# A change to a kernel

A Trainium2 kernel in raw Bass. Each change is traced through the code before it is run; then its result is given, and at the end why.

## The inputs

From the reference program:

~~~python
D_MODEL = 1024
BATCH = 1
SEQ = 512
DEPTH = 1
GRID_W = 64
CTX_LEN = 256
MIX_W = D_MODEL
NA_HEADS = 8
NA_HEAD_DIM = 64
NA_W = NA_HEADS * NA_HEAD_DIM
NA_KH = 8
NA_KW = 16
SGU_GROUPS = 8
SGU_W = MIX_W - NA_W
SGU_GROUP_DIM = SGU_W // SGU_GROUPS
SGU_CHUNK = 128
IN_COLS = 3 * NA_W + 2 * SGU_W
N_GROUPS = 4
EXPERTS_PER_GROUP = 4
N_EXPERTS = N_GROUPS * EXPERTS_PER_GROUP
TOP_K = 2
D_EXPERT = D_MODEL // 2
N_MOD = 6
EPS = 1e-6
DEPTH_2 = 2
D_MIX = D_MODEL
D_CONV = D_MIX // 4
D_LRU = D_MIX // 4
D_ATTN = D_MIX // 2
CONV_KERNEL = 31
LRU_HEADS = 4
LRU_HEAD_DIM = D_LRU // LRU_HEADS
LRU_CONV = 4
LRU_C = 8.0
HEAD_DIM = 64
N_Q_HEADS = D_ATTN // HEAD_DIM
N_KV_HEADS = 2
GQA_REP = N_Q_HEADS // N_KV_HEADS
KV_DIM = N_KV_HEADS * HEAD_DIM
WINDOW = 128
BLOCK = 128
REL_BUCKETS = 32
REL_MAX_DIST = 128
D_FF = 2816
ALPHA = (2.0 * DEPTH_2) ** 0.25
BETA = (8.0 * DEPTH_2) ** -0.25
LN_EPS = 1e-5
D_IN = 2 * D_CONV + 2 * D_LRU + D_ATTN + 2 * KV_DIM
def setup_inputs(seed=0):
    out = dict(first_inputs(seed))
    for name, value in second_inputs(seed + 1).items():
        if name != "x":
            out[name + "_2"] = value
    return out
def setup_inputs(seed=0):
    import zlib
    import numpy as np
    out = dict(_drawn_inputs(seed))
    spreads = {}
    factors = {'q_gain': 8.0,
     'k_gain': 8.0,
     'rpb': 8.0,
     'sgu_ln': 200.0,
     'sgu_b': 200.0,
     'out_gain': 16.587,
     'rg_b': 200.0,
     're_b': 200.0,
     'conv_dw_b_2': 8.0,
     'conv_ln_g_2': 3.138,
     'conv_ln_b_2': 8.0,
     'lru_conv_b_2': 3.857,
     'lru_ba_2': 64.0,
     'lru_bx_2': 31.638,
     'attn_sinks_2': 23.436,
     'rg_w': 2.889,
     're_w': 3.533,
     'w1': 2.746,
     'rel_bias_2': 2.782}
    for name, (base, spread) in spreads.items():
        noise = np.random.default_rng([zlib.crc32(name.encode()), seed]).standard_normal(out[name].shape)
        drawn = base * np.exp(spread * noise) if base else spread * noise
        out[name] = __import__('jax').numpy.asarray(drawn.astype(out[name].dtype))
    for name, factor in factors.items():
        out[name] = (out[name] * factor).astype(out[name].dtype)
    return out
~~~

## The kernel

This version passes the check below. Parts that the changes do not touch are left out, as marked.

~~~python
import concourse.bass as bass
from concourse import mybir
from contextlib import ExitStack
import numpy as np
import math
f32 = mybir.dt.float32
f32r = mybir.dt.float32r
ALU = mybir.AluOpType
ACT = mybir.ActivationFunctionType
AX = mybir.AxisListType
ds = bass.ds
P = 128
SEQ = 512
D = 1024
KC = D // P
TB = SEQ // P
HALF = 512
LAYERS = 2
D_FF = 2816
FC = D_FF // P
# ... lines 21 to 29 left out
CONV_K = 31
LRU_K = 4
LRU_C = 8.0
QH = 8
BAND = 2 * P
NEG = -1e30
REL_BUCKETS = 32
REL_MAX_DIST = 128
DIST = 3 * P
CTX = 256
CB_ = CTX // P
EPS = 1e-6
NCOL = 5
NB_ROWS = 8
GRID = 64
KW = 16
RP = 2 * GRID - 1
NDR = 15
WCOLS = 32
QCOLS = 16
WIN = NB_ROWS * WCOLS
W_FROM = [0, 8, 24, 32]
W_KIND = [0, 1, 1, 2]
GROUPS, EPG, EXPERTS = 4, 4, 16
D_EXP = 512
MAX_BLOCKS = 23
N_WIN = 4 * 7
ADA_WHOLE = KC // 2
N_FIRST = N_WIN + 8
class Tile:
    def __init__(self, at, pairs=0):
        self.at, self.pairs, self.slot = at, pairs, at % 2
    def plus(self, n):
        return self.at + n + 2 * self.pairs
    def loads(self):
        return 16 * (self.at // 2 + 1) + 16 * self.pairs
class DistanceRows:
    def __init__(self, nc, room, sem, A, PS):
        self.nc, self.A, self.PS = nc, A, PS
        self.rows = nc.dram_tensor("dist_rows", [QH, P, DIST], f32, kind="Internal").ap()
# ... lines 70 to 72 left out
        self.loaded, self.widened, self.product, self.ready, self.stored = [sem("dist_" + n) for n in ("loaded", "widened", "product", "ready", "stored")]
    def loads(self, sp):
        sp.dma_start(self.bucket_hot, self.A["bucket_hot"]).then_inc(self.loaded, 16)
        sp.dma_start(self.relb, self.A["rel_bias_2"]).then_inc(self.loaded, 16)
        sp.dma_start(self.mask, self.A["distance_mask"]).then_inc(self.loaded, 16)
# ... lines 78 to 94 left out
def shared(nc, ctx):
    S = Shared()
    sb = lambda n, shape, dt=f32: ctx.enter_context(nc.sbuf_tensor(n, shape, dt))
    sem = lambda n: ctx.enter_context(nc.semaphore(n))
    S.xtok = sb("xtok", [P, TB, D])
    S.xT_hi = sb("xT_hi", [P, KC, SEQ], f32r)
    S.xT_lo = sb("xT_lo", [P, KC, SEQ], f32r)
    S.raw = sb("w_raw", [P, 4, D])
    S.whi = sb("w_part_hi", [P, 2, D], f32r)
    S.wlo = sb("w_part_lo", [P, 2, D], f32r)
    S.ident = sb("identity", [P, P])
    S.PS = ctx.enter_context(nc.psum_tensor("PS", [P, 8, 512], f32))
    S.w_loaded = [sem("w_loaded0"), sem("w_loaded1")]
    S.w_hi, S.w_lo, S.w_used = sem("w_hi_ready"), sem("w_lo_ready"), sem("w_used")
    return S
def first_block(nc, ctx0, S, A, stop=None):
    xtok, xT_hi, xT_lo, raw, whi, wlo, ident, PS = S.xtok, S.xT_hi, S.xT_lo, S.raw, S.whi, S.wlo, S.ident, S.PS
    w_loaded, w_hi, w_lo, w_used = S.w_loaded, S.w_hi, S.w_lo, S.w_used
    ctx = ctx0.enter_context(ExitStack())
    own_sems = []
    def sem(n):
        own_sems.append(nc.alloc_semaphore(n))
        return own_sems[-1]
    def sb(c, n, shape, dt=f32):
        return c.enter_context(nc.sbuf_tensor(n, shape, dt))
# ... lines 120 to 123 left out
    def split_hi(t):
        nc.scalar.wait_ge(w_loaded[t.slot], t.loads())
        if t.plus(-1) > 0:
            nc.scalar.wait_ge(w_used, t.plus(-1))
        nc.scalar.activation(whi[:, t.slot, :], raw[:, t.slot, :], ACT.Copy).then_inc(w_hi, 1)
    def split_lo(t):
        nc.vector.wait_ge(w_hi, t.plus(1))
        nc.vector.tensor_tensor(wlo[:, t.slot, :], raw[:, t.slot, :], whi[:, t.slot, :].bitcast(f32), ALU.subtract).then_inc(w_lo, 1)
    def product(out, a, a_at, b, b_at, first, last):
        nc.tensor.matmul(out, a[0][a_at], b[0][b_at], start=first, stop=False)
        nc.tensor.matmul(out, a[0][a_at], b[1][b_at], start=False, stop=False)
        return nc.tensor.matmul(out, a[1][a_at], b[0][b_at], start=False, stop=last)
    W = (whi, wlo)
    XT = (xT_hi, xT_lo)
    ga_row = sb(ctx, "ga_row", [P, D])
    modT = sb(ctx, "modT", [P, 2, KC, 2])
    eps6 = sb(ctx, "eps6", [P, 1])
    ssum = sb(ctx, "sum_of_squares", [P, 8])
    tmp = sb(ctx, "evac_tmp1", [P, 2, SEQ])
    out_gT = sb(ctx, "out_gainT", [P, KC])
    v_rows = nc.dram_tensor("v_rows", [SEQ, HALF], f32, kind="Internal").ap()
    ys = nc.dram_tensor("expert_rows", [MAX_BLOCKS * P, D], f32, kind="Internal").ap()
    xs_rows = nc.dram_tensor("slot_rows", [(MAX_BLOCKS + 1) * P, D], f32, kind="Internal").ap()
    s_in, s_c, s_cb, s_scb = sem("x_loaded"), sem("c_loaded"), sem("c_silu"), sem("c_bcast")
    ADA_LOADS = ((0, 4), (4, 8), (8, 12), (12, 14), (14, 16))
    s_aw = [sem(f"ada_w{k}") for k in range(len(ADA_LOADS))]
    s_brow, s_x = sem("ada_bias_rows"), sem("x_in")
    s_cl, a_hi, a_lo, a_used = sem("c_parts"), sem("ada_hi"), sem("ada_lo"), sem("ada_used")
    s_rows, s_wide, s_out, s_xn = sem("ada_rows"), sem("ada_spread"), sem("ada_out"), sem("x_normed")
# ... lines 153 to 163 left out
    late_rows = nc.dram_tensor("late_rows", [4, D], f32, kind="Internal").ap()
# ... lines 165 to 174 left out
    with nc.Block() as block:
        @block.sync
        def _(sp):
            sp.dma_start(c2[:, :, :], A["cT"]).then_inc(s_c, 16)
            for i, (q0, q1) in enumerate(ADA_LOADS):
                if i == 1:
                    sp.dma_start(xtok[:, :, :], A["x"][0].rearrange("(b p) d -> p b d", p=P)).then_inc(s_x, 16)
                sec, k0 = q0 // KC, q0 % KC
                sp.dma_start(wada[:, q0:q1, :], A["w_ada"][0, k0 * P:(k0 + q1 - q0) * P, sec * D:(sec + 1) * D].rearrange("(k p) n -> p k n", p=P)).then_inc(s_aw[i], 16)
            for n in range(2):
                w_in_tile(sp, n)
            sp.dma_start(xn[:, TB:, :], A["ctx"][0].rearrange("(b p) d -> p b d", p=P)).then_inc(s_ctx, 16)
        @block.gpsimd
        def _(pool):
            nc.gpsimd.memset(sc4[:, :, 2:4], 0.0)
            nc.gpsimd.memset(eps6[:, :], EPS)
            pool.drain().then_inc(s_rps, 1)
# ... lines 192 to 228 left out
        def _(dve):
            V = nc.vector
            def section_out(n):
                dve.wait_ge(s_wide, n + 1)
                src = PS[:, rows_bank[n], 0:2 * KC].rearrange("p (c v) -> p c v", v=2)
# ... lines 234 to 284 left out
    ug = sb(keep, "u_gelu", [P, TB, HALF])
    vs = sb(keep, "vs_tok", [P, TB, HALF])
# ... lines 287 to 291 left out
    sqb = raw[:, 2:4, :].rearrange("p a n -> p (a n)").rearrange("p (b n) -> p b n", n=HALF)
# ... lines 293 to 301 left out
    HC = (hc_hi, hc_lo)
    def chunk(i):
        kc, of_ctx = i % KC, i // KC
        src = PS[:, 4 + kc // 2, kc % 2 * CTX:(kc % 2 + 1) * CTX] if of_ctx else PS[:, kc, :]
        parts = (hc_hi[:, kc, :], hc_lo[:, kc, :]) if of_ctx else (xT_hi[:, kc, :], xT_lo[:, kc, :])
        return src, modT[:, 0, kc, of_ctx:of_ctx + 1], modT[:, 1, kc, of_ctx:of_ctx + 1], parts, tmp[:, kc % 2, 0:src.shape[-1]]
    def modulate_act(act, i):
        src, b, s, (hi, _), full = chunk(i)
# ... lines 310 to 315 left out
        nc.scalar.activation(hi, src, ACT.Identity, bias=b, scale=s).then_inc(hi1, 1)
    def modulate_dve(dve, i):
        src, b, s, (hi, lo), full = chunk(i)
# ... lines 319 to 328 left out
    late = ((3, 0.0), (4, 1.0), (5, 0.0), (2, 0.0))
# ... lines 330 to 348 left out
    with nc.Block() as block:
# ... lines 350 to 389 left out
        def _(pe):
# ... lines 391 to 394 left out
            for n in range(N_WIN):
                g, kp = n // 4, n % 4
# ... lines 397 to 412 left out
                src, nb = (XT, TB) if g < NCOL else (HC, CB_)
# ... lines 414 to 474 left out
        def _(dve):
# ... lines 476 to 503 left out
            def vs_norm(step):
# ... lines 505 to 508 left out
                if step == 1:
# ... lines 510 to 512 left out
                    V.tensor_copy(ssum[:, 0:TB], sqb[:, 1, 0:2 * TB].rearrange("p (b v) -> p b v", v=2)[:, :, 1]).then_inc(lnv, 1)
# ... lines 514 to 523 left out
            def late_sum(p):
# ... lines 525 to 534 left out
                if kc == KC - 1:
                    dve.drain().then_inc(s_rows, 1)
            def late_row(n):
                s = LATE_TURN[n]
                dve.wait_ge(s_wide, 2 + s + 1)
                dve.wait_ge(s_brow, 32 + 16 * len(late))
                V.scalar_tensor_tensor(late_sums[s % 2][late_on(s), 0:D], PS[late_on(s), late_banks(n), :].rearrange("p a n -> p (a n)"), late[s][1], late_bias[late_on(s), :], ALU.add, ALU.add)
                dve.drain().then_inc(s_out, 1)
            for g in range(7):
                for kp in range(4):
# ... lines 545 to 560 left out
                    if g == 5:
                        dve.wait_ge(ev_a, kp + 1)
# ... lines 563 to 583 left out
    S.distance_rows = DistanceRows(nc, raw, sem, A, PS)
    PAIRS_ = 2 * 8
    prob = k_tok[:, 0:4, :].rearrange("p (s i) n -> p s i n", i=2)
    pT = sqb.rearrange("p (s i) (j q) -> p s i j q", i=2, q=P)
    ona = q_tok
# ... lines 589 to 591 left out
    MERGE_ROWS = [2, 3, 0, 1]
    s_vp = sem("v_windows_odd")
    def value_rows(queue, b):
        for j in range(2):
            src = bass.AP(v_rows.tensor, (4 * j * GRID + W_FROM[b]) * HALF, [[GRID * HALF, 4], [HALF, WCOLS], [1, HALF]])
            queue.dma_start(v_win[b][:, j * HALF:(j + 1) * HALF], src).then_inc((s_vw, s_vp)[b // 2], 16)
# ... lines 598 to 603 stand in the diff
            nc.gpsimd.memset(zero[:, :], 0.0).then_inc(s_own, 1)
            pool.drain()
            for c in range(4):
                pool.wait_ge(ev_a, 4 + c + 1)
                for p in range(2):
# ... lines 609 to 619 left out
            nc.gpsimd.memset(vs[:, 0:2, :], 0.0).then_inc(s_z, 1)
            pool.wait_ge(s_vp, 16 * 4)
        @block.sync
        def _(sp):
            S.distance_rows.loads(sp)
            for b in range(2):
                value_rows(sp, b)
            sp.dma_start(ga_row[:, :], late_rows[3, :].partition_broadcast(P)).then_inc(s_lst, 16)
            S.distance_rows.stores(sp)
            for n in range(2):
                w_out_tile(sp, n)
            sp.wait_ge(s_z, 1)
            sp.dma_start(ys[MIN_BLOCKS * P:, :].rearrange("(j p) d -> p j d", p=P),
                         vs[:, 0:2, :].rearrange("p a n -> p (a n)").unsqueeze(1).to_broadcast([P, MAX_BLOCKS - MIN_BLOCKS, D])).then_inc(s_zd, 16)
            sp.wait_ge(s_zd, 16)
            sp.wait_ge(s_lst, 80)
# ... lines 636 to 705 left out
        def _(act):
# ... lines 707 to 722 left out
            for u in range(PAIRS_):
# ... lines 724 to 728 left out
                nc.scalar.activation(pT[:, u % 2, 0, :, :].rearrange("p j q -> p (j q)"), PS[:, 4, :], ACT.Copy).then_inc(a_pt, 1)
# ... lines 730 to 732 left out
                if u == TB:
                    act.drain()
                    nc.scalar.activation(ssum[:, 0:TB], ssum[:, 0:TB], ACT.Sqrt, bias=eps6[:, 0:1], scale=1.0 / HALF).then_inc(sgr, 1)
        @block.vector
        def _(dve):
# ... lines 738 to 758 left out
            def finish(u):
                h = u // 2
                dve.wait_ge(a_o, u + 1)
                at = u % 2 * 2
                V.tensor_tensor(ona[:, at:at + 2, h * HD:(h + 1) * HD], PS[:, 6 + u % 2, 0:2 * P].rearrange("p (b d) -> p b d", d=P)[:, :, h % 2 * HD:(h % 2 + 1) * HD],
                                dn[:, u % 4, :].unsqueeze(2).to_broadcast([P, 2, HD]), ALU.mult).then_inc(a_oo, 1)
# ... lines 765 to 784 left out
            for u in range(PAIRS_):
# ... lines 786 to 792 left out
                if u == TB + 1:
                    dve.wait_ge(sgr, 1)
                    V.reciprocal(ssum[:, 0:TB], ssum[:, 0:TB])
                if TB + 2 <= u < 2 * TB + 2:
                    b = u - TB - 2
                    V.tensor_scalar(ug[:, b, :], ug[:, b, :], ssum[:, b:b + 1], None, ALU.mult)
            finish(PAIRS_ - 1)
# ... lines 800 to 930 stand in the diff
    keep.close()
    under.close()
    if stop == "attn":
        ctx.close()
        return
    moe = ExitStack()
    hf = sb(moe, "h_ffn", [P, TB, D])
# ... lines 938 to 943 left out
    late = sb(moe, "late_constants", [P, 32])
    RAW, PART, FIRST, NT = 12, 6, 8, 12
# ... lines 946 to 952 left out
    def load_up(sp, s, e, n):
        src = A["w1" if n < 4 else "w3"][0, e, n % 4 * 2 * P:(n % 4 + 1) * 2 * P, :].rearrange("a (p k) n -> p (a k) n", p=P)
        sp.dma_start(e_raw(s).rearrange("p (a n) -> p a n", n=D_EXP), src).then_inc(e_ld[s % RAW], 16)
    def load_down(sp, s, e, k):
        src = A["w2"][0, e, k * P:(k + 1) * P, :].rearrange("a (k p) n -> p (a k) n", p=P)
        sp.dma_start(e_raw(s).rearrange("p (a n) -> p a n", n=D), src).then_inc(e_ld[s % RAW], 16)
    xs_tok = sb(moe, "slot_tokens", [P, D])
# ... lines 960 to 965 left out
    e_hi, e_lo, e_used, e_sc, e_xs, e_xt, e_xh, e_xl, e_sl, e_hd, e_tr, e_hh, e_hl, e_y, e_st, e_all = [
        sem("ex_" + n) for n in ("hi", "lo", "used", "rows_scattered", "rows_loaded", "rows_tr", "rows_hi", "rows_lo", "silu", "hid", "tr",
                                 "hT_hi", "hT_lo", "y", "store", "all_stored")]
    e_half, e_half_hi, e_half_lo = [sem("ex_first_half_" + n) for n in ("tr", "hi", "lo")]
    class At:
        def __init__(self, j, n, back=0, turns=None):
# ... lines 972 to 978 left out
            self.loads = turns * 16 + 16 * (self.slot // RAW + 1)
    def tail(engine):
        near, last = [engine.value_load(plan[0:1, at:at + 1], min_val=EXPERTS - 2, max_val=MAX_BLOCKS) for at in (26, 25)]
        return lambda n: At(None, n, turns=near), lambda n: At(None, n, turns=last), last
    def wait_lo(engine, t):
        engine.wait_ge(e_lo, t.done)
    def expert_lo(t):
        nc.vector.wait_ge(e_hi, t.done)
        nc.vector.tensor_tensor(e_wlo(t.slot), e_raw(t.slot), e_whi(t.slot).bitcast(f32), ALU.subtract).then_inc(e_lo, 1)
# ... lines 988 to 993 stand in the diff
    hfT = sb(rt, "hfT", [P, KC, SEQ])
    hf_hi, hf_lo = sb(rt, "h_ffn_hi", [P, TB, D], f32r), sb(rt, "h_ffn_lo", [P, TB, D], f32r)
    in_first = sb(rt, "first_slots_hot", [P, TB, P], f32r)
    rw = sb(rt, "router_w", [P, KC, 20])
    rbT = sb(rt, "router_b", [20, 1])
    lower = sb(rt, "before", [P, P])
# ... lines 1000 to 1002 left out
    lgT = sb(rt, "logitsT", [20, SEQ])
    SETS = TB * (1 + GROUPS)
    r80 = sb(rt, "r80", [P, 6, SETS, 4])
    top = sb(rt, "set_tops", [P, 4, SETS])
# ... lines 1007 to 1010 left out
    jk = sb(rt, "slot_constants", [P, 2, 16])
    over = sb(rt, "over", [P, 16, 3])
    jmore = sb(rt, "block_constants", [P, 2, 24])
    bj = sb(rt, "by_block", [P, 24, 16])
    bjf = sb(rt, "by_block_sum", [P, 32])
# ... lines 1016 to 1026 stand in the diff
        sp.wait_ge(q_n, TB)
        for n in range(FIRST - 2, FIRST):
# ... lines 1029 to 1034 stand in the diff
        pool.drain().then_inc(q_x, 1)
        pool.wait_ge(q_slots, 1)
# ... lines 1037 to 1054 stand in the diff
        nc.scalar.activation(r1[:, 2, :], r1[:, 1, :], ACT.Exp).then_inc(q_e2, 1)
        nc.scalar.activation(r80[:, 5, 0:TB, :], r80[:, 4, 0:TB, :], ACT.Exp).then_inc(q_e2, 1)
        for n in range(3, PART):
            expert_hi(n)
        for h in range(2):
# ... lines 1060 to 1080 stand in the diff
        nc.tensor.matmul(PS[:, 4, 0:TB * 16], ones[:, :], masks, start=True, stop=True)
        nc.tensor.matmul(PS[:, 5, 0:TB * 16], lower[:, :], masks, start=True, stop=True).then_inc(q_rk, 1)
        pe.wait_ge(q_hh, TB)
        pe.wait_ge(q_slots, 2)
        def chosen(hot, bank, h):
            for b in range(TB):
                for part in (hf_hi, hf_lo):
                    last = nc.tensor.matmul(PS[:, bank + h, :], hot[:, b, :], part[:, b, h * HALF:(h + 1) * HALF], start=b == 0 and part is hf_hi, stop=b == TB - 1 and part is hf_lo)
            return last
# ... lines 1090 to 1113 stand in the diff
        TS(jmore[:, 0, :], jrow[:, 0:24], -float(EXPERTS), None, ALU.add)
        STT(jmore[:, 1, :], jrow[:, 0:24], float(EXPERTS), jrow[:, 0:24], ALU.is_lt, ALU.mult)
        for b in range(TB):
            dve.wait_ge(q_hh, b + 1)
            TT(hf_lo[:, b, :], hf[:, b, :], hf_hi[:, b, :].bitcast(f32), ALU.subtract)
        four = lambda a: a.unsqueeze(2).to_broadcast([P, SETS, 4])
        lg, hot_1, hot_2, work = [r80[:, k, :, :] for k in range(4)]
        top_1, top_2, gap, which = [top[:, k, :] for k in range(4)]
        def first_max(src, best, hot):
            V.tensor_reduce(best, src, AX.X, ALU.max)
            dr()
            TT(work, src, four(best), ALU.is_equal)
            dr()
            TT(work, work, first4[:, :].unsqueeze(1).to_broadcast([P, SETS, 4]), ALU.mult)
            dr()
            V.tensor_reduce(which, work, AX.X, ALU.max)
            dr()
            TT(hot, work, four(which), ALU.is_equal)
# ... lines 1132 to 1138 stand in the diff
        V.tensor_copy(r16[:, 3, :, :].rearrange("p b (g e) -> p b g e", e=4), hot_g.unsqueeze(3).to_broadcast([P, TB, 4, 4]))
        STT(r80[:, 4, :, :], hot_1, NEG, lg, ALU.mult, ALU.add)
        dr()
        first_max(r80[:, 4, :, :], top_2, hot_2)
        for k, hot in ((0, hot_1), (1, hot_2)):
            TT(r16[:, k, :, :], of_group(hot)[:, :, 4:20], r16[:, 3, :, :], ALU.mult)
        TT(gap, top_2, top_1, ALU.subtract)
        dr()
        TT(r16[:, 2, :, :], r16[:, 0, :, :], r16[:, 1, :, :], ALU.add)
        dr().then_inc(q_m, 1)
        by_set = lambda t: t.rearrange("p (b s) -> p b s", b=TB)
        TT(r80[:, 5, 0:TB, :], by_set(gap)[:, :, 1:5], hot_g, ALU.mult)
        TT(r80[:, 4, 0:TB, :], of_group(lg)[:, :, 0:4], by_set(top_1)[:, :, 0:1].to_broadcast([P, TB, 4]), ALU.subtract).then_inc(q_e1, 1)
# ... lines 1152 to 1155 left out
        earlier = r16[:, 4, :, :]
# ... lines 1157 to 1187 left out
        TT(in_first[:, :, :], jrow[:, :].unsqueeze(1).to_broadcast([P, TB, P]), r1[:, 0, :].unsqueeze(2).to_broadcast([P, TB, P]), ALU.is_equal).then_inc(q_slots, 1)
# ... lines 1189 to 1202 left out
        for at, more in ((24, 0), (25, 1), (26, 2)):
# ... lines 1204 to 1224 left out
        TT(gates[:, 1, :], gates[:, 0, :], r1[:, 2, :], ALU.mult).then_inc(q_gates, 1)
        dve.wait_ge(q_in, 2)
        TT(in_first[:, :, :], jrow[:, :].unsqueeze(1).to_broadcast([P, TB, P]), late[:, 24:28].unsqueeze(2).to_broadcast([P, TB, P]), ALU.is_equal).then_inc(q_in2, 1)
# ... lines 1228 to 1244 left out
    def experts_sp(sp, first_tile):
        router_sp(sp)
        def rows(j):
            sp.dma_start(xs_tok[:, :], xs_rows[ds(j * P, P), :]).then_inc(e_xs, 16)
        for n in range(RAW - FIRST, FIRST):
            wait_lo(sp, At(0, n - RAW + FIRST))
# ... lines 1251 to 1302 left out
    def experts_pe(pe):
        router_pe(pe)
        def rows_T(n, more):
            rows = yb if isinstance(n, int) and n == 2 else xs_tok
# ... lines 1307 to 1377 left out
    def experts_act(act):
# ... lines 1379 to 1382 left out
        def hi(t):
# ... lines 1384 to 1387 left out
        def rows_hi(n):
            act.wait_ge(e_xt, n)
            nc.scalar.activation(xs_hi[:, :, :].rearrange("p k n -> p (k n)"), PS[:, 0:2, :].rearrange("p a n -> p (a n)"), ACT.Copy).then_inc(e_xh, 1)
# ... lines 1391 to 1408 left out
        def turn(j, first):
            hi(At(j, 0))
            hi(At(j, 1))
            if first:
                silu(1, At(0, 3))
                for n in range(2, 5):
                    hi(At(j, n))
            act.wait_ge(e_used, At(j, 7, 1).done)
            rows_hi(j + 1)
            for n in range(5 if first else 2, 7):
                hi(At(j, n))
            hidden_hi(j)
            for n in range(7, 10):
                hi(At(j, n))
            if not first:
                send(j - 1)
            silu(j + 1, At(j, 3))
            hi(At(j, 10))
            hi(At(j, 11))
# ... lines 1428 to 1437 left out
    def experts_dve(dve):
        router_dve(dve)
        V = nc.vector
        lo = expert_lo
# ... lines 1442 to 1468 left out
        def turn(j, first):
            for n in range(5 if first else 2):
                lo(At(j, n))
            hidden(j, At(j, 7, 1))
            rows_lo(j + 1)
            for n in range(5 if first else 2, 7):
                lo(At(j, n))
            hidden_lo(j)
            if not first:
                rows_out(j - 1, At(j, 11, 1).done)
            for n in range(7, 12):
                lo(At(j, n))
# ... lines 1481 to 1491 left out
    S.ys, S.slot_i, S.gates, S.g_last, S.gf_row = ys, late_slot_i, gates, late[:, 4:8], gf_row
    S.e_used, S.in_lastT, S.in_lastT_ready, S.last_rows, S.gates_set = e_used, in_lastT, l_hotT, (sl, hid), q_gates
    S.experts_sp, S.experts_pool, S.experts_pe, S.experts_act, S.experts_dve = experts_sp, experts_pool, experts_pe, experts_act, experts_dve
# ... lines 1495 to 1499 left out
    S.finish_first = finish
# ... lines 1501 to 1507 left out
CUT = SEQ // 2
class Part:
    def __init__(self, n, hi, lo, used, free, first=0, turns=0):
        self.n, self.hi, self.lo = n, hi, lo
        self.made = n + 1 + 4 * turns
        self.room = n - 3 + 4 * turns
        self.loads = 16 * (n // 4 + 1) + 16 * turns
        self.used, self.first = used + 4 * turns, first
        self.free = free + 4 * turns if free else None
def second_block(nc, ctx, S, A, out):
    xtok, xT_hi, xT_lo, ident, PS = S.xtok, S.xT_hi, S.xT_lo, S.ident, S.PS
    whi, wlo = S.whi, S.wlo
    def sem(n):
        return ctx.enter_context(nc.semaphore(n))
    def sb(c, n, shape, dt=f32):
        return c.enter_context(nc.sbuf_tensor(n, shape, dt))
    flat = lambda t: t.rearrange("p a n -> p (a n)")
    raw = [S.raw[:, k, :] for k in range(4)]
    w_loaded = [sem(f"w2_loaded{k}") for k in range(4)]
    w_hi, w_lo, w_used = sem("w2_hi_ready"), sem("w2_lo_ready"), sem("w2_used")
# ... lines 1528 to 1531 left out
    def split_hi(t):
        nc.scalar.wait_ge(w_loaded[t.n % 4], t.loads)
        if t.free is not None:
            nc.scalar.wait_ge(w_used, t.free)
        nc.scalar.activation(t.hi, raw[t.n % 4], ACT.Copy).then_inc(w_hi, 1)
    def split_lo(t):
        nc.vector.wait_ge(w_hi, t.made)
        nc.vector.tensor_tensor(t.lo, raw[t.n % 4], t.hi.bitcast(f32), ALU.subtract).then_inc(w_lo, 1)
    def product(out, a, a_at, b, b_at, first, last):
        nc.tensor.matmul(out, a[0][a_at], b[0][b_at], start=first, stop=False, skip_group_check=True)
        nc.tensor.matmul(out, a[0][a_at], b[1][b_at], start=False, stop=False, skip_group_check=True)
        return nc.tensor.matmul(out, a[1][a_at], b[0][b_at], start=False, stop=last, skip_group_check=True)
    XT = (xT_hi, xT_lo)
# ... lines 1545 to 1547 left out
    FIRST = [0, 66, 88, 154, 220, 242]
# ... lines 1549 to 1556 left out
    def ffn_tile(s, k, h=None, tail=None, turns=0):
# ... lines 1558 to 1560 left out
        if k < 2 * UP_HEAD:
            at = FC - 12 + 2 * (k - 2)
# ... lines 1563 to 1590 left out
    def down_src(l, j, n):
        half, kp = n // (FC // 2), n % (FC // 2)
# ... lines 1593 to 1597 left out
    MOUT_ORDER = [2, 3, 0, 1]
    def mout_src(l, n):
        half, kp = n // 4, MOUT_ORDER[n % 4]
# ... lines 1601 to 1621 left out
    def sums(b, h):
        at = xtok[:, b, h * HALF:(h + 1) * HALF]
# ... lines 1624 to 1639 left out
    def ln_finish_dve(dve, s, half, rows_done=None):
        at = slice(2 * half, 2 * half + 2)
# ... lines 1642 to 1655 left out
    def transposes(pe, s, half):
        if s:
            pe.wait_ge(ln_done, 2 * (s - 1) + half + 1)
        else:
            pe.wait_ge(rows_in, 2 * half + 2)
        for kc in (0, 4, 1, 5, 2, 6, 3, 7):
            for i in range(2):
                last = nc.tensor.transpose(turned(half, kc)[0][:, i * P:(i + 1) * P], xtok[:, 2 * half + i, kc * P:(kc + 1) * P], ident[:, :])
            last.then_inc(tr_done, 1)
    def turn_act(act, s, half, kc):
        src, cols = turned(half, kc)
# ... lines 1667 to 1672 left out
        src, cols = turned(half, kc)
# ... lines 1674 to 1721 left out
                def _(pool):
                    if s == 0:
                        S.experts_pool(pool)
                        for b in range(TB):
                            for k in range(2):
                                nc.gpsimd.indirect_dma_start(out=y_rows[2 * b + k], out_offset=None, in_=S.ys[:, :], in_offset=bass.IndirectOffsetOnAxis(ap=S.slot_i[:, k * TB + b:k * TB + b + 1], axis=0)).then_inc(y_in[b], 16)
                        nc.gpsimd.memset(eps[:, :], LN_EPS)
                        nc.gpsimd.memset(ones_ch[:, :], 1.0 / 256.0)
                        pool.drain().then_inc(consts_set, 1)
# ... lines 1731 to 2032 left out
                def _(sp):
                    sp.dma_start(small[:, :, 0:42], A["mix_small_2"][l]).then_inc(m["small_loaded"], 16)
                    sp.dma_start(sink_l[:, :], A["attn_sinks_2"][l, :].partition_broadcast(P)).then_inc(m["small_loaded"], 16)
                    for n in (4, 5):
                        load_tile(sp, T(n), mix_src(l, n))
                    sp.dma_start(bias_tab[:, :, :], S.distance_rows.table()).then_inc(m["table_in"], 16)
                    sp.wait_ge(m["pads_set"], l + 1)
                    for ch in range(2):
                        for hh in range(2):
                            for dst, src in ((gate_a, "lru_wa_2"), (gate_x, "lru_wx_2")):
                                sp.dma_start(dst[hh * HD:(hh + 1) * HD, ch, hh * HD:(hh + 1) * HD], A[src][l, 2 * ch + hh]).then_inc(m["gates_loaded"], 16)
                    for n in range(6, N_MIN):
                        load_tile(sp, T(n), mix_src(l, n))
                    norm_rows(sp, s)
                @block.gpsimd
                def _(pool):
                    nc.gpsimd.memset(glu[:, :, 0:CONV_K - 1], 0.0)
                    nc.gpsimd.memset(gate_a[:, :, :], 0.0)
                    nc.gpsimd.memset(gate_x[:, :, :], 0.0)
                    nc.gpsimd.memset(xb[:, :, 0:LRU_K - 1], 0.0)
                    pool.drain()
                    for p in range(2):
                        nc.gpsimd.memset(k_lo[own[1 - p], p, :].bitcast(f32), 0.0)
                    pool.drain().then_inc(m["pads_set"], 1)
# ... lines 2057 to 2276 left out
                def _(sp):
                    for n in range(4):
                        load_tile(sp, Unplaced(TO(0).n + n), mout_src(l, n))
                @block.gpsimd
                def _(pool):
                    nc.gpsimd.tensor_tensor(xc[:, :, :], xc[:, :, :], i_g[:, :, :], ALU.mult).then_inc(m["gated_in"], 1)
# ... lines 2283 to 2429 left out
                def _(sp):
                    for n in range(4, N_MOUT):
                        load_tile(sp, TO(n), mout_src(l, n))
                    ahead.load(sp)
# ... lines 2434 to 2526 left out
    at = np.arange(3 * P)
# ... lines 2528 to 2553 left out
    rows = np.full((8, NDR, RP + 1), NEG, np.float32)
    rows[:, :, GRID - KW:GRID + KW - 1] = g("rpb")[0]
    qr, qc, kr, kc = np.ogrid[0:NB_ROWS, 0:QCOLS, 0:NB_ROWS, 0:WCOLS]
# ... lines 2557 to 2559 left out
        at = np.where((col >= start) & (col < start + KW), GRID - 1 + col - QCOLS * b - qc, RP)
# ... lines 2561 to 2571 left out
    rows = [g("conv_dw_w_2")] + [g(n)[:, None] for n in ("conv_dw_b_2", "conv_ln_g_2", "conv_ln_b_2")] + [g("lru_conv_w_2")] + [
        g(n)[:, None] for n in ("lru_conv_b_2", "lru_ba_2", "lru_bx_2", "lru_lambda_2")]
# ... lines 2574 to 2576 left out
def build(nc, A, out):
    with ExitStack() as ctx:
        S = shared(nc, ctx)
# ... lines 2580 to 2592 left out
~~~

## The check

Each version is built for the chip and then run in the instruction-level simulator with its race detector on. The run must end, and the outputs must be finite and agree with the reference within bounds. A version can fail by a data race, a semaphore race, a deadlock, NaN or inf, wrong values, a read of memory that it has not written, or a refusal by the build. The simulator fills memory that was never written with NaN and refuses most reads of bytes that still belong to an earlier tile.

## Change 1, to the kernel above

~~~diff
--- before.py
+++ after.py
@@ -598,6 +598,10 @@
     def w_out_tile(sp, n):
         half, kp = n // 4, MERGE_ROWS[n % 4]
         load_tile(sp, Tile(N_WIN + n), A["w_out"][0, kp * 2 * P:(kp + 1) * 2 * P, half * HALF:(half + 1) * HALF].rearrange("(k p) n -> p k n", p=P))
+    spent = [s_c, s_cb, s_scb, s_brow, s_x, s_cl, a_hi, a_lo, a_used, s_wide, s_out]
+    nc.clear_and_free_semaphores(spent)
+    for old in spent:
+        own_sems.remove(old)
     with nc.Block() as block:
         @block.gpsimd
         def _(pool):
@@ -800,131 +804,173 @@
     s_sr, tr5, hi5, rd5 = [sem("mrg_" + n) for n in ("root", "tr", "hi", "ready")]
     s_late_in = sem("late_rows_loaded")
     s_n, s_rows, s_sum = sem("mrg_norm"), sem("mrg_rows_out"), sem("mrg_rows_summed")
+    ROW_ORDER = [(0, 0), (1, 0), (0, 1), (2, 0), (1, 1), (3, 0), (2, 1), (3, 1)]
     MERGE_ORDER = [4, 5, 6, 7, 0, 1, 2, 3]
     s_z2, s_xsz = sem("zeros_set_again"), sem("slots_cleared")
-    spent = [s_c, s_cb, s_scb, s_brow, s_x, s_cl, a_hi, a_lo, a_used, s_wide, s_out]
-    nc.clear_and_free_semaphores(spent)
-    for old in spent:
-        own_sems.remove(old)
-    with nc.Block() as block:
-        @block.gpsimd
-        def _(pool):
-            nc.gpsimd.memset(sqb[:, 0:2, :], 0.0).then_inc(s_z2, 1)
-            pool.wait_ge(s_z2, 1)
-            pool.dma_start(xs_rows.rearrange("(j p) d -> p j d", p=P),
-                           sqb[:, 0:2, :].rearrange("p a n -> p (a n)").unsqueeze(1).to_broadcast([P, MAX_BLOCKS + 1, D])).then_inc(s_xsz, 16)
-            pool.wait_ge(s_xsz, 16)
-        @block.sync
-        def _(sp):
-            for n in range(2, 8):
-                w_out_tile(sp, n)
-            for k, row in enumerate((1, 0)):
-                sp.wait_ge(w_lo, N_WIN + 7 + k)
-                sp.dma_start(raw[:, k, :], late_rows[row, :].partition_broadcast(P)).then_inc(s_late_in, 16)
-            sp.wait_ge(s_late_in, 32)
-        @block.scalar
-        def _(act):
-            def turn(i):
-                kc = MERGE_ORDER[i]
-                act.wait_ge(tr5, i + 1)
-                if i % 2 == 0:
-                    if i:
-                        act.wait_ge(rd5, i - 1)
-                    nc.scalar.activation(tmp[:, 0, :], PS[:, 4 + i % 4, :], ACT.Copy, scale=out_gT[:, kc:kc + 1])
-                nc.scalar.activation(xT_hi[:, kc, :], PS[:, 4 + i % 4, :], ACT.Copy, scale=out_gT[:, kc:kc + 1]).then_inc(hi5, 1)
-            split_hi(Tile(N_WIN))
-            turn(0)
-            turn(1)
-            split_hi(Tile(N_WIN + 1))
-            turn(2)
-            turn(3)
+    def merge_pool(pool):
+        nc.gpsimd.memset(sqb[:, 0:2, :], 0.0).then_inc(s_z2, 1)
+        pool.wait_ge(s_z2, 1)
+        pool.dma_start(xs_rows.rearrange("(j p) d -> p j d", p=P),
+                       sqb[:, 0:2, :].rearrange("p a n -> p (a n)").unsqueeze(1).to_broadcast([P, MAX_BLOCKS + 1, D])).then_inc(s_xsz, 16)
+        pool.wait_ge(s_xsz, 16)
+    def merge_sp(sp):
+        for n in range(2, 8):
+            w_out_tile(sp, n)
+        for k, row in enumerate((1, 0)):
+            sp.wait_ge(w_lo, N_WIN + 7 + k)
+            sp.dma_start(raw[:, k, :], late_rows[row, :].partition_broadcast(P)).then_inc(s_late_in, 16)
+    def merge_act(act):
+        def turn(i):
+            kc = MERGE_ORDER[i]
+            act.wait_ge(tr5, i + 1)
+            if i % 2 == 0:
+                if i:
+                    act.wait_ge(rd5, i - 1)
+                nc.scalar.activation(tmp[:, 0, :], PS[:, 4 + i % 4, :], ACT.Copy, scale=out_gT[:, kc:kc + 1])
+            nc.scalar.activation(xT_hi[:, kc, :], PS[:, 4 + i % 4, :], ACT.Copy, scale=out_gT[:, kc:kc + 1]).then_inc(hi5, 1)
+        split_hi(Tile(N_WIN))
+        turn(0)
+        turn(1)
+        split_hi(Tile(N_WIN + 1))
+        turn(2)
+        turn(3)
+        for b in range(TB):
+            nc.scalar.activation(vs[:, b, :], ona[:, b, :], ACT.Square, accum_out=ssum[:, b:b + 1])
+        act.drain()
+        nc.scalar.activation(ssum[:, 0:TB], ssum[:, 0:TB], ACT.Sqrt, bias=eps6[:, 0:1], scale=1.0 / HALF).then_inc(s_sr, 1)
+        split_hi(Tile(N_WIN + 2))
+        for i in range(4, KC):
+            turn(i)
+        def tail_hi(n):
+            t = Tile(N_WIN + n)
+            act.wait_ge(w_loaded[t.slot], t.loads())
+            if n >= 6:
+                act.wait_ge(w_used, N_WIN + n - 3)
+            nc.scalar.activation(out_hi[:, n - 4, :] if n < 6 else whi[:, t.slot, :], raw[:, t.slot, :], ACT.Copy).then_inc(w_hi, 1)
+        def square(b, half, summed):
+            at = b + TB * half
+            act.wait_ge(s_sum, summed)
+            nc.scalar.activation(xs_tok[:, 0:HALF], xtok[:, b, half * HALF:(half + 1) * HALF], ACT.Square, accum_out=ssum[:, at:at + 1])
+            act.drain()
+            if half:
+                nc.scalar.activation(ssum[:, at:at + 1], ssum[:, at:at + 1], ACT.Sqrt, bias=late[:, 28 + b:29 + b], scale=1.0 / D).then_inc(s_root, 1)
+            else:
+                nc.scalar.activation(late[:, 28 + b:29 + b], ssum[:, at:at + 1], ACT.Identity, bias=eps6[:, 0:1], scale=1.0 / D)
+            act.drain()
+        split_hi(Tile(N_WIN + 3))
+        for n in range(4, 8):
+            tail_hi(n)
+        for k, (b, half) in enumerate(ROW_ORDER):
+            square(b, half, k + 1)
+    def merge_dve(dve):
+        V = nc.vector
+        def turned_v(b):
+            dve.wait_ge(q_tr, b + 1)
+            V.tensor_copy(hfT[:, KC // 2:, b * P:(b + 1) * P], PS[:, 2 * (b % 2) + 1, :].rearrange("p (k n) -> p k n", n=P)).then_inc(q_ev_v, 1)
+        def turn(i):
+            kc = MERGE_ORDER[i]
+            dve.wait_ge(hi5, i + 1)
+            if i % 2 == 1:
+                dve.drain()
+                V.tensor_scalar(tmp[:, 1, :], PS[:, 4 + i % 4, :], out_gT[:, kc:kc + 1], None, ALU.mult)
+                dve.drain()
+            V.tensor_tensor(xT_lo[:, kc, :], tmp[:, i % 2, :], xT_hi[:, kc, :].bitcast(f32), ALU.subtract).then_inc(rd5, 1)
+        split_lo(Tile(N_WIN))
+        turn(0)
+        turn(1)
+        split_lo(Tile(N_WIN + 1))
+        turn(2)
+        turn(3)
+        dve.wait_ge(s_sr, 1)
+        V.reciprocal(ssum[:, 0:TB], ssum[:, 0:TB])
+        dve.drain()
+        for b in range(TB):
+            V.tensor_scalar(ona[:, b, :], ona[:, b, :], ssum[:, b:b + 1], None, ALU.mult)
+        dve.drain().then_inc(s_n, 1)
+        split_lo(Tile(N_WIN + 2))
+        for i in range(4, KC):
+            turn(i)
+        def residual(b, half):
+            x = xtok[:, b, half * HALF:(half + 1) * HALF]
+            V.tensor_tensor(tmp[:, b % 2, :], PS[:, 4 * half + b, :], ga_row[:, half * HALF:(half + 1) * HALF], ALU.mult)
+            dve.drain()
+            V.tensor_tensor(x, x, tmp[:, b % 2, :], ALU.add).then_inc(s_sum, 1)
+            dve.drain()
+        def tail_lo(n):
+            t = Tile(N_WIN + n)
+            hi, lo = (out_hi[:, n - 4, :], out_lo[:, n - 4, :]) if n < 6 else (whi[:, t.slot, :], wlo[:, t.slot, :])
+            dve.wait_ge(w_hi, t.plus(1))
+            V.tensor_tensor(lo, raw[:, t.slot, :], hi.bitcast(f32), ALU.subtract).then_inc(w_lo, 1)
+        def rows(b):
+            at = TB + b
+            dve.wait_ge(s_root, b + 1)
+            V.reciprocal(ssum[:, at:at + 1], ssum[:, at:at + 1])
+            dve.drain()
+            V.scalar_tensor_tensor(hf[:, b, :], xtok[:, b, :], ssum[:, at:at + 1], scf_row, ALU.mult, ALU.mult)
+            dve.drain()
+            V.tensor_tensor(hf[:, b, :], hf[:, b, :], shf_row, ALU.add).then_inc(q_n, 1)
+        split_lo(Tile(N_WIN + 3))
+        for n in range(4, 7):
+            tail_lo(n)
+        dve.wait_ge(w_used, N_WIN + 4)
+        residual(0, 0)
+        tail_lo(7)
+        residual(1, 0)
+        dve.wait_ge(s_rows, 1)
+        residual(0, 1)
+        residual(2, 0)
+        dve.wait_ge(s_late_in, 32)
+        rows(0)
+        dve.wait_ge(s_rows, 2)
+        residual(1, 1)
+        residual(3, 0)
+        rows(1)
+        dve.wait_ge(s_rows, 3)
+        residual(2, 1)
+        rows(2)
+        dve.wait_ge(s_rows, 4)
+        residual(3, 1)
+        turned_v(0)
+        turned_v(1)
+        rows(3)
+        turned_v(2)
+        turned_v(3)
+    def merge_pe(pe):
+        def transposes(i):
+            kc = MERGE_ORDER[i]
+            src = ug if kc >= 4 else ona
             for b in range(TB):
-                nc.scalar.activation(vs[:, b, :], ona[:, b, :], ACT.Square, accum_out=ssum[:, b:b + 1])
-            act.drain()
-            nc.scalar.activation(ssum[:, 0:TB], ssum[:, 0:TB], ACT.Sqrt, bias=eps6[:, 0:1], scale=1.0 / HALF).then_inc(s_sr, 1)
-            split_hi(Tile(N_WIN + 2))
-            for i in range(4, KC):
-                turn(i)
-            for n in range(3, 8):
-                split_hi(Tile(N_WIN + n))
+                to = PS[:, 4 + i % 4, b * P:(b + 1) * P] if kc >= 4 else PS[:, 4 + i % 4, :].rearrange("p (r b c) -> p b r c", b=TB, r=NB_ROWS)[:, b]
+                last = nc.tensor.transpose(to, src[:, b, (kc % 4) * P:(kc % 4 + 1) * P], ident[:, :])
+            last.then_inc(tr5, 1)
+        for i in range(4):
+            transposes(i)
+        for n in range(4):
+            kp = MERGE_ROWS[n]
+            t = Tile(N_WIN + n)
+            pe.wait_ge(rd5, 2 * n + 2)
+            pe.wait_ge(w_lo, t.plus(1))
             for b in range(TB):
-                act.wait_ge(s_sum, b + 1)
-                nc.scalar.activation((vs, ug)[b // 2][:, 2 * (b % 2):2 * (b % 2) + 2, :].rearrange("p a n -> p (a n)"), xtok[:, b, :], ACT.Square, accum_out=ssum[:, b:b + 1])
-            act.drain()
-            nc.scalar.activation(ssum[:, 0:TB], ssum[:, 0:TB], ACT.Sqrt, bias=eps6[:, 0:1], scale=1.0 / D)
-        @block.vector
-        def _(dve):
-            V = nc.vector
-            def turn(i):
-                kc = MERGE_ORDER[i]
-                dve.wait_ge(hi5, i + 1)
-                if i % 2 == 1:
-                    dve.drain()
-                    V.tensor_scalar(tmp[:, 1, :], PS[:, 4 + i % 4, :], out_gT[:, kc:kc + 1], None, ALU.mult)
-                    dve.drain()
-                V.tensor_tensor(xT_lo[:, kc, :], tmp[:, i % 2, :], xT_hi[:, kc, :].bitcast(f32), ALU.subtract).then_inc(rd5, 1)
-            split_lo(Tile(N_WIN))
-            turn(0)
-            turn(1)
-            split_lo(Tile(N_WIN + 1))
-            turn(2)
-            turn(3)
-            dve.wait_ge(s_sr, 1)
-            V.reciprocal(ssum[:, 0:TB], ssum[:, 0:TB])
-            dve.drain()
-            for b in range(TB):
-                V.tensor_scalar(ona[:, b, :], ona[:, b, :], ssum[:, b:b + 1], None, ALU.mult)
-            dve.drain().then_inc(s_n, 1)
-            split_lo(Tile(N_WIN + 2))
-            for i in range(4, KC):
-                turn(i)
-            def residual(b, half):
-                x = xtok[:, b, half * HALF:(half + 1) * HALF]
-                V.tensor_tensor(tmp[:, b % 2, :], PS[:, 4 * half + b, :], ga_row[:, half * HALF:(half + 1) * HALF], ALU.mult)
-                dve.drain()
-                last = V.tensor_tensor(x, x, tmp[:, b % 2, :], ALU.add)
-                if half:
-                    last.then_inc(s_sum, 1)
-                dve.drain()
-            for n in range(3, 8):
-                split_lo(Tile(N_WIN + n))
-                if n == 5:
-                    dve.wait_ge(w_used, N_WIN + 4)
-                    for b in range(TB):
-                        residual(b, 0)
-            for b in range(TB):
-                dve.wait_ge(s_rows, b + 1)
-                residual(b, 1)
-        @block.tensor
-        def _(pe):
-            def transposes(i):
-                kc = MERGE_ORDER[i]
-                src = ug if kc >= 4 else ona
-                for b in range(TB):
-                    to = PS[:, 4 + i % 4, b * P:(b + 1) * P] if kc >= 4 else PS[:, 4 + i % 4, :].rearrange("p (r b c) -> p b r c", b=TB, r=NB_ROWS)[:, b]
-                    last = nc.tensor.transpose(to, src[:, b, (kc % 4) * P:(kc % 4 + 1) * P], ident[:, :])
-                last.then_inc(tr5, 1)
-            for i in range(4):
-                transposes(i)
-            for n in range(8):
-                half, kp = n // 4, MERGE_ROWS[n % 4]
+                for kk in range(2):
+                    kc = 2 * kp + kk
+                    last = product(PS[:, b, :], XT, (slice(None), kc, slice(b * P, (b + 1) * P)), W, (slice(None), t.slot, slice(kk * HALF, (kk + 1) * HALF)), n == 0 and kk == 0, n == 3 and kk == 1)
+            last.then_inc(w_used, 1)
+            if n == 0:
+                pe.wait_ge(s_n, 1)
+                for i in range(4, KC):
+                    pe.wait_ge(rd5, i - 3)
+                    transposes(i)
+        for b in range(TB):
+            for n in range(4, 8):
+                kp = MERGE_ROWS[n - 4]
                 t = Tile(N_WIN + n)
-                if half == 0:
-                    pe.wait_ge(rd5, 2 * n + 2)
-                pe.wait_ge(w_lo, t.plus(1))
-                for b in range(TB):
-                    for kk in range(2):
-                        kc = 2 * kp + kk
-                        last = product(PS[:, 4 * half + b, :], XT, (slice(None), kc, slice(b * P, (b + 1) * P)), W, (slice(None), t.slot, slice(kk * HALF, (kk + 1) * HALF)), n % 4 == 0 and kk == 0, n % 4 == 3 and kk == 1)
-                    if n == 7:
-                        last.then_inc(s_rows, 1)
-                if n < 7:
-                    last.then_inc(w_used, 1)
-                if n == 0:
-                    pe.wait_ge(s_n, 1)
-                    for i in range(4, KC):
-                        pe.wait_ge(rd5, i - 3)
-                        transposes(i)
+                parts, at = ((out_hi, out_lo), n - 4) if n < 6 else (W, t.slot)
+                if b == 0:
+                    pe.wait_ge(w_lo, t.plus(1))
+                for kk in range(2):
+                    kc = 2 * kp + kk
+                    last = product(PS[:, 4 + b, :], XT, (slice(None), kc, slice(b * P, (b + 1) * P)), parts, (slice(None), at, slice(kk * HALF, (kk + 1) * HALF)), n == 4 and kk == 0, n == 7 and kk == 1)
+            last.then_inc(s_rows, 1)
     att.close()
     proj.close()
     table.close()
@@ -988,6 +1034,10 @@
     def scatter(i):
         k, b = i // TB, i % TB
         nc.gpsimd.indirect_dma_start(out=xs_rows[:, :], out_offset=bass.IndirectOffsetOnAxis(ap=slot_i[:, k, b:b + 1], axis=0), in_=hf[:, b, :], in_offset=None).then_inc(e_sc, 16)
+    tail_parts = ExitStack()
+    out_hi, out_lo = [sb(tail_parts, f"out_parts_{n}", [P, 2, D], f32r) for n in ("hi", "lo")]
+    tail_parts.close()
+    s_root = sem("row_root")
     rt = ExitStack()
     shf_row, scf_row = raw[:, 1, :], raw[:, 0, :]
     gf_loaded = sem("gf_row_loaded")
@@ -1016,11 +1066,15 @@
     q_ld, q_n, q_tr, q_ev, q_ev_v, q_lgT, q_lgT_out, q_lg, q_e1, q_e2, q_m, q_rk, q_x, q_hh, q_slots, q_in, q_xs, q_plan, q_gates, q_in2, q_xs2 = [sem("rt_" + n) for n in (
         "loaded", "norm", "tr", "evac", "evac_v", "logitsT", "logitsT_out", "logits", "exp_in", "exp_out", "mask", "rank", "ones_set", "rows_hi", "slots", "first_hot", "first_rows", "plan_set", "gates_set", "second_hot", "second_rows")]
     def router_sp(sp):
+        merge_sp(sp)
         for d, n in ((rw[:, :, :], "router_w"), (lower[:, :], "before"), (first4[:, :], "first4"), (jrow[:, :], "jrow")):
             sp.dma_start(d, A[n]).then_inc(q_ld, 16)
         sp.dma_start(rbT[0:4, :], A["rg_b"][0].unsqueeze(1)).then_inc(q_ld, 16)
         sp.dma_start(rbT[4:20, :], A["re_b"][0].rearrange("g e -> (g e)").unsqueeze(1)).then_inc(q_ld, 16)
-        for n in range(FIRST - 2):
+        for n in range(FIRST - 4):
+            load_up(sp, n, slice(0, 1), n)
+        sp.wait_ge(s_xsz, 16)
+        for n in range(FIRST - 4, FIRST - 2):
             load_up(sp, n, slice(0, 1), n)
         for n in range(RAW - FIRST):
             load_up(sp, FIRST + n, slice(1, 2), n)
@@ -1029,6 +1083,7 @@
             load_up(sp, n, slice(0, 1), n)
         sp.dma_start(gf_row[:, :], late_rows[2, :].partition_broadcast(P)).then_inc(gf_loaded, 16)
     def router_pool(pool):
+        merge_pool(pool)
         nc.gpsimd.memset(ones[:, :], 1.0)
         nc.gpsimd.memset(unit16[:, :], 1.0)
         nc.gpsimd.memset(r16[:, 4, 0, :], 0.0)
@@ -1037,18 +1092,22 @@
         for i in range(5):
             scatter(i)
     def router_act(act):
+        merge_act(act)
         def expert_hi(n):
             t = At(0, n)
             act.wait_ge(e_ld[t.slot % RAW], t.loads)
             nc.scalar.activation(e_whi(t.slot), e_raw(t.slot), ACT.Copy).then_inc(e_hi, 1)
-        for kc in range(0, KC, 2):
-            act.wait_ge(q_tr, kc + 1)
-            nc.scalar.activation(hfT[:, kc, :], PS[:, kc, :], ACT.Copy).then_inc(q_ev, 1)
+        def turned_a(b):
+            act.wait_ge(q_tr, b + 1)
+            nc.scalar.activation(hfT[:, 0:KC // 2, b * P:(b + 1) * P], PS[:, 2 * (b % 2), :].rearrange("p (k n) -> p k n", n=P), ACT.Copy).then_inc(q_ev, 1)
+        def rows_hi(b):
+            nc.scalar.activation(hf_hi[:, b, :], hf[:, b, :], ACT.Copy).then_inc(q_hh, 1)
         for b in range(TB):
-            act.wait_ge(q_n, b + 1)
-            nc.scalar.activation(hf_hi[:, b, :], hf[:, b, :], ACT.Copy).then_inc(q_hh, 1)
-        act.wait_ge(q_lgT, 1)
-        nc.scalar.activation(lgT[:, :], PS[0:20, 0, :], ACT.Identity, bias=rbT[:, 0:1]).then_inc(q_lgT_out, 1)
+            turned_a(b)
+            rows_hi(b)
+        for at, n in ((slice(0, 3 * P), 3), (slice(3 * P, SEQ), 4)):
+            act.wait_ge(q_lgT, n)
+            nc.scalar.activation(lgT[:, at], PS[0:20, 4, at], ACT.Identity, bias=rbT[:, 0:1]).then_inc(q_lgT_out, 1)
         for n in range(3):
             expert_hi(n)
         act.wait_ge(q_e1, 2)
@@ -1060,21 +1119,34 @@
             act.wait_ge(q_in, h + 1)
             nc.scalar.activation(xs_tok[:, h * HALF:(h + 1) * HALF], PS[:, 6 + h, :], ACT.Copy).then_inc(q_xs, 1)
     def router_pe(pe):
-        for b in range(TB):
+        merge_pe(pe)
+        def turned_rows(b):
             pe.wait_ge(q_n, b + 1)
             for kc in range(KC):
-                last = nc.tensor.transpose(PS[:, kc, b * P:(b + 1) * P], hf[:, b, kc * P:(kc + 1) * P], ident[:, :])
-                if b == TB - 1:
-                    last.then_inc(q_tr, 1)
+                last = nc.tensor.transpose(PS[:, 2 * (b % 2) + kc // 4, kc % 4 * P:(kc % 4 + 1) * P], hf[:, b, kc * P:(kc + 1) * P], ident[:, :])
+            last.then_inc(q_tr, 1)
+        def logits(b):
+            pe.wait_ge(q_ev, b + 1)
+            pe.wait_ge(q_ev_v, b + 1)
+            for kc in range(KC):
+                last = nc.tensor.matmul(PS[0:20, 4, b * P:(b + 1) * P], rw[:, kc, :], hfT[:, kc, b * P:(b + 1) * P], start=kc == 0, stop=kc == KC - 1, skip_group_check=True)
+            last.then_inc(q_lgT, 1)
+        def tokens_first(b):
+            return nc.tensor.transpose(PS[:, 5, b * 20:(b + 1) * 20], lgT[:, b * P:(b + 1) * P], ident[0:20, 0:20])
+        turned_rows(0)
+        turned_rows(1)
         pe.wait_ge(q_ld, 96)
-        for kc in range(KC):
-            pe.wait_ge(q_ev_v if kc % 2 else q_ev, kc // 2 + 1)
-            last = nc.tensor.matmul(PS[0:20, 0, :], rw[:, kc, :], hfT[:, kc, :], start=kc == 0, stop=kc == KC - 1)
-        last.then_inc(q_lgT, 1)
+        logits(0)
+        turned_rows(2)
+        logits(1)
+        turned_rows(3)
+        logits(2)
+        logits(3)
         pe.wait_ge(q_lgT_out, 1)
-        for b in range(TB):
-            last = nc.tensor.transpose(PS[:, 1, b * 20:(b + 1) * 20], lgT[:, b * P:(b + 1) * P], ident[0:20, 0:20])
-        last.then_inc(q_lg, 1)
+        for b in range(3):
+            tokens_first(b)
+        pe.wait_ge(q_lgT_out, 2)
+        tokens_first(3).then_inc(q_lg, 1)
         pe.wait_ge(q_x, 1)
         pe.wait_ge(q_m, 1)
         masks = r16[:, 2, :, :].rearrange("p b n -> p (b n)")
@@ -1090,24 +1162,10 @@
         for h in range(2):
             chosen(in_first, 6, h).then_inc(q_in, 1)
     def router_dve(dve):
+        merge_dve(dve)
         V = nc.vector
         TT, TS, STT = V.tensor_tensor, V.tensor_scalar, V.scalar_tensor_tensor
         dr = dve.drain
-        V.reciprocal(ssum[:, 0:TB], ssum[:, 0:TB])
-        dr()
-        def scaled(b):
-            STT(hf[:, b, :], xtok[:, b, :], ssum[:, b:b + 1], scf_row, ALU.mult, ALU.mult)
-        def shifted(b):
-            TT(hf[:, b, :], hf[:, b, :], shf_row, ALU.add).then_inc(q_n, 1)
-        scaled(0)
-        for b in range(TB):
-            dr()
-            if b + 1 < TB:
-                scaled(b + 1)
-            shifted(b)
-        for kc in range(1, KC, 2):
-            dve.wait_ge(q_tr, kc + 1)
-            V.tensor_copy(hfT[:, kc, :], PS[:, kc, :]).then_inc(q_ev_v, 1)
         dve.wait_ge(q_ld, 96)
         TS(jk[:, 0, :], jrow[:, 0:16], float(P), None, ALU.mult)
         TS(jk[:, 1, :], jrow[:, 0:16], -float(P), float(P * (EXPERTS - 1)), ALU.mult, ALU.add)
@@ -1132,7 +1190,7 @@
             dr()
         of_group = lambda t: t.rearrange("p (b s) e -> p b (s e)", b=TB)
         dve.wait_ge(q_lg, 1)
-        V.tensor_copy(lg.rearrange("p s e -> p (s e)"), PS[:, 1, 0:SETS * 4])
+        V.tensor_copy(lg.rearrange("p s e -> p (s e)"), PS[:, 5, 0:SETS * 4])
         dr()
         first_max(lg, top_1, hot_1)
         hot_g = of_group(hot_1)[:, :, 0:4]
~~~

### Trace

1. The diff in order.
 - The `spent` clear moves ahead of the attention block.
 - The merge `Block` becomes `merge_pool/sp/act/dve/pe`, called at the head of the router functions. `ROW_ORDER` and per-half `square` are new, SP's `s_late_in` wait moves to DVE, and `w_used` now counts only four merge tiles.
 - `out_hi/out_lo` are allocated in `tail_parts` and released before `rt`; `s_root` is new.
 - `router_sp` waits on `s_xsz` before loads 4 and 5.
 - Router transposes go to banks 0-3 by `b`, logits to bank 4 per `b`, logits transposes to bank 5.
 - `lgT` is evacuated in two column ranges, and DVE's old norm code is removed.

2. Early clear. Does anything in the attention block still use a spent semaphore? The printed lines there use `s_lst`, `s_z`, `s_zd`, `ev_a`, `sgr` and `s_own`. `s_brow`, `s_wide` and `s_out` appear in `late_row`, inside the earlier block. Part of the attention block is left out; nothing printed conflicts.

3. `out_hi/out_lo` hold 2*1024*4 = 8192 bytes each, 16384 together. The first `rt` tensor is `hfT`, 8*512*4 = 16384 bytes, so `hfT` takes their place if addresses are stacked. Can `hfT` be written while PE still reads the parts? `turned_a(0)` and `turned_v(0)` wait for `q_tr` 1, set by a PE transpose after all of `merge_pe`. The Trainium skill's TensorE page says matmuls complete in program order, so those reads have ended.

4. Weight slots. Tile 4 is converted to `out_hi[:,0]` and tile 5 to `out_hi[:,1]`. Tile 6 writes `whi` slot 0, last read for tile 2, and waits for `w_used` N_WIN+3; tile 7 waits for N_WIN+4, for tile 3. PE increments `w_used` once for each of tiles 0 to 3, so both values are reached. DVE's `wlo` writes follow through `w_hi`. For b=0 PE waits on `w_lo` for each of tiles 4 to 7; later b reuse the same parts. Closed.

5. Raw rows. SP overwrites `raw[:,0]` after `w_lo` N_WIN+7, when tile 6 has been split, and `raw[:,1]` after N_WIN+8. DVE waits `s_late_in` 32 before `rows(0)`; with two DMAs of 16, 32 means both landed. Loads 4 and 5 wait for the zero-fill DMA that reads `sqb`; loads 6 and 7 wait for `q_n` 4. The bodies of `e_raw` and `e_whi` are left out, so their exact overlays stay undecided.

6. Residuals. DVE's order is (0,0),(1,0),(0,1),(2,0),(1,1),(3,0),(2,1),(3,1), with `s_sum` 1 to 8. ACT's `ROW_ORDER` waits for exactly those values. `s_root` 1, 2, 3, 4 follow sums 3, 5, 7, 8. `rows(0)` needs sum 3, and DVE has reached 4; `rows(1)` needs 5, reached 6; `rows(2)` needs 7, reached 7; `rows(3)` needs 8, reached 8. `late[:,28+b]` is written by the half-0 square and drained before the half-1 square reads it as a bias. No cycle here.

7. Does DVE waiting in `turned_v(0)` and `turned_v(1)` before `rows(3)` deadlock? PE's `turned_rows(0)` and `(1)` need `q_n` 1 and 2, both given earlier. `logits(0)` needs `q_ev` 1, from ACT after its eighth square, whose `s_sum` 8 precedes `turned_v(0)`. `turned_rows(3)` needs `q_n` 4, after `turned_v(1)`, whose `q_tr` 2 PE has already given. It ends.

8. Banks 0-3. `turned_rows(0)` writes banks 0 and 1 after `rows(0)`, which follows residuals (0,0) and (1,0). `turned_rows(1)` writes banks 2 and 3 after `rows(1)`, which follows (2,0) and (3,0). `turned_rows(2)` rewrites 0 and 1 after `logits(0)` has waited for both evacuations; `turned_rows(3)` rewrites 2 and 3 after `logits(1)`. ACT reads bank 2*(b%2), DVE the next one. These are ordered by whole bank.

9. Bank 4 as logits storage. PE writes `PS[0:20, 4, b * P:(b + 1) * P]` for b = 0 to 3. The residual read of bank 4 ended before `turned_v(0)`, so the first write is ordered. Each group stops before the next `start`, whose clearing of bits leaves earlier columns' data in place, so the values survive.

10. Is the split read of bank 4 ordered against the last logits group? ACT runs `(slice(0, 3 * P), 3), (slice(3 * P, SEQ), 4)`. At `q_lgT` 3 it reads columns 0 to 383, partitions 0 to 19. PE's sequence is `logits(2)` (which gives `q_lgT` 3) and then `logits(3)`, with no instruction between. `logits(3)` waits only for `q_ev` 4 and `q_ev_v` 4. ACT gives `q_ev` 4 in `turned_a(3)`, before `rows_hi(3)` and before the `lgT` read; DVE gives `q_ev_v` 4 in `turned_v(3)`, without regard to that read. PE waits for `q_lgT_out` only after `logits(3)`.

11. So PE may write columns 384 to 511 of bank 4 while ACT reads columns 0 to 383, both in partitions 0 to 19: the same bank and quadrant. The Trainium skill's PSUM page says two engines on one bank and quadrant at once raise `PSUM_COLLISION` even at disjoint columns, and that colliding reads mostly return wrong data. The overlap is the natural schedule: ACT is released by the end of `logits(2)`, and PE then has eight fp32 matmuls to issue.

12. Does another wait cover it? The old router read `PS[0:20, 0, :]` after one `q_lgT`, with every matmul over. Nothing comparable remains. The second ACT read (`q_lgT` 4) comes after the last logits write, and `tokens_first` writes bank 5, so those two close. The later writes to banks 4 and 5 follow `q_m`, behind DVE's copy of bank 5.

13. Pool's `ones` and `r16` memsets follow only `s_xsz`, with no wait on `ug` or `ona` reads. Whether they share bytes depends on allocations left out, so this stays a minor doubt.

14. Weighing: the merge counts, slots and raw-row reuse hold. The fault met first is the unordered ACT read and PE write in bank 4, a conflict of banks rather than of bytes. The forecast is a PSUM conflict report; the remaining doubt is whether the detector counts disjoint columns.

Verdict before the run: it fails with a data race (chance of passing: 42 in 100).

### Result

The version failed with a data race.

~~~text
PsumBankConflict: PSUM bank conflict (core 0): Activation READ(PS) and the earlier PE WRITE(PS) both use PSUM bank 4, partitions 0-31, and nothing orders them: the earlier instruction is PE instruction #1425 and engine Activation is only synchronized with PE instructions through #1417.
Prior Instruction I-4836 :  PE Matmult out=[dt.float32@PS_set+2432:[[4096, 20], [1, 128]]] in=[dt.float32@hfT_set+3968:[[4096, 128], [1, 128]], dt.float32@router_w_set+140:[[160, 128], [1, 20]]] start_tensor_calc=False stop_tensor_calc=True tile_size=(128, 32) tile_position=(0, 0)  update:S[rt_logitsT]++1
Current Instruction I-3270 : ACT Activation wait:S[rt_logitsT]>=3 out=[dt.float32@logitsT_set:[[512, 20], [1, 384]]] in=[dt.float32@PS_set+2048:[[4096, 20], [1, 384]], dt.float32@router_b_set:[[1, 20], [1, 1]], 1, 0] func=ActivationFunctionType.Identity  update:S[rt_logitsT_out]++1
~~~

## Trying a fix

Step 10 found it: the read I-3270 is released by `q_lgT` 3 (`rt_logitsT`), knows PE through #1417, and meets #1425, the last matmul of `logits(3)`, in bank 4, partitions 0-31. One repair is to hold `logits(3)` until `q_lgT_out` 1; moving the existing wait keeps the split.

~~~diff
--- before.py
+++ after.py
@@ -1142,6 +1142,6 @@
         turned_rows(3)
         logits(2)
+        pe.wait_ge(q_lgT_out, 1)
         logits(3)
-        pe.wait_ge(q_lgT_out, 1)
         for b in range(3):
             tokens_first(b)
~~~

`logits(3)` now starts after the first bank 4 read has completed, and the second read already waits for `q_lgT` 4. No cycle arises: that first read needs only `q_lgT` 3 and `turned_a(3)`, both fed by earlier PE work. Counts and space are unchanged. The first three `tokens_first` calls still follow `q_lgT_out` 1. The remaining risk is a later fault in the overlays of left-out allocations, so a pass is likely but not certain. Chance of passing: 86 in 100.

The patched version passed the check.

The pass confirms that the added order removes the reported conflict and that no later fault shows in the check; the patched version was not run on a chip. It cures the fault and gives up the overlap of `logits(3)` with the first read. Putting the fourth block in bank 6 would keep it, so holding `logits(3)` back is one repair and not the only one. "needs only `q_lgT` 3 and `turned_a(3)`" omits `rows_hi(3)`, which precedes the read but adds no wait.

## Why change 1 failed

The deciding rule is the one that the check applied, and the Trainium skill's PSUM page says it of the chip: a TensorE write and a ScalarE read must not overlap in one bank and quadrant, whichever columns they touch. A chip would be harmed whenever the two overlap in time (not run). Before the change, the lone `q_lgT` increment came after the last logits matmul, so no logits matmul could meet the read.

The trace in hindsight. Steps 10 and 11 decided it, and they hold. The result settles the doubt left in step 14: the detector does count disjoint columns. Steps 2, 5 and 13 touched left-out lines: the early clear, the overlays of `e_raw` and `e_whi`, and Pool's memsets. The patched version keeps all three unchanged, so the check has no objection to them; on a chip they are not run.

To carry over. When one evacuation of a PSUM bank is split so that it starts before the last matmuls into that bank, check by bank and quadrant, not by column, whether a wait holds the remaining writes back until the read has ended.
